# A change to a kernel

A Trainium2 kernel in raw Bass. Each change is traced through the code before it is run; then its result is given, and at the end why.

## The inputs

From the reference program:

~~~python
D_MODEL = 1024
BATCH = 1
SEQ = 1024
DEPTH = 1
DEC_BATCH = 1
DEC_SEQ = 64
PAST_LEN = 512
CHUNK = 64
EPS = 1e-6
BRANCH_W = D_MODEL // 2
GLA_HEADS = 4
GLA_DK = BRANCH_W // 8
GLA_DV = BRANCH_W // GLA_HEADS
GLA_LOWRANK = 16
GLA_TAU = 16.0
GDN_HEADS = 4
GDN_DK = BRANCH_W // GDN_HEADS
GDN_DV = BRANCH_W // GDN_HEADS
CONV_W = 4
S5_WIDTH = BRANCH_W
S5_GROUP = 16
S5_GROUPS = S5_WIDTH // S5_GROUP
S5_STATE = 64
GLA_QK = GLA_HEADS * GLA_DK
GLA_V = GLA_HEADS * GLA_DV
GDN_QK = GDN_HEADS * GDN_DK
GDN_V = GDN_HEADS * GDN_DV
GDN_CONV_CH = 2 * GDN_QK + GDN_V
IN_SIZES = (GLA_QK, GLA_QK, GLA_V, GLA_V, GLA_LOWRANK, GDN_CONV_CH, GDN_HEADS, GDN_HEADS, GDN_V, S5_WIDTH)
D_IN = 2 * GLA_QK + 2 * GLA_V + GLA_LOWRANK + GDN_CONV_CH + 2 * GDN_HEADS + GDN_V + S5_WIDTH
MOE_GROUPS = 4
EXPERTS_PER_GROUP = 4
N_EXPERTS = MOE_GROUPS * EXPERTS_PER_GROUP
TOP_K = 2
D_FF_EXPERT = D_MODEL // 4
kernel_name = 'hybrid_gla_gdn_s5_hmoe_streaming_step'
~~~

The reference program's inputs, by name, type and shape:

~~~text
x_prompt: float32 [1, 1024, 1024]
x_sample: float32 [1, 64, 1024]
c_prompt: float32 [1, 1024]
c_sample: float32 [1, 1024]
state_gla: float32 [1, 1, 4, 64, 128]
state_gdn: float32 [1, 1, 4, 128, 128]
cache_gdn_conv: float32 [1, 1, 3, 1536]
state_s5_re: float32 [1, 1, 32, 64]
state_s5_im: float32 [1, 1, 32, 64]
norm1_w: float32 [1, 1024]
norm2_w: float32 [1, 1024]
final_norm_w: float32 [1024]
w_ada: float32 [1, 1024, 6144]
b_ada: float32 [1, 6144]
w_in: float32 [1, 1024, 4120]
w_alpha_up: float32 [1, 16, 256]
b_alpha: float32 [1, 256]
gla_norm_w: float32 [1, 128]
conv_w: float32 [1, 4, 1536]
gdn_a_log: float32 [1, 4]
gdn_dt_bias: float32 [1, 4]
gdn_norm_w: float32 [1, 128]
s5_a_re: float32 [1, 32, 64]
s5_a_im: float32 [1, 32, 64]
s5_log_dt: float32 [1, 32]
s5_b_re: float32 [1, 32, 64, 16]
s5_b_im: float32 [1, 32, 64, 16]
s5_c_re: float32 [1, 32, 16, 64]
s5_c_im: float32 [1, 32, 16, 64]
s5_d: float32 [1, 512]
w_glu: float32 [1, 512, 512]
b_glu: float32 [1, 512]
w_br_a: float32 [1, 512, 1024]
w_br_b: float32 [1, 512, 1024]
w_br_c: float32 [1, 512, 1024]
w_gate: float32 [1, 1024, 3072]
b_gate: float32 [1, 3072]
w_out: float32 [1, 1024, 1024]
w_route_group: float32 [1, 1024, 4]
b_route_group: float32 [1, 4]
w_route_expert: float32 [1, 1024, 16]
b_route_expert: float32 [1, 16]
w_exp_gate: float32 [1, 16, 1024, 256]
w_exp_up: float32 [1, 16, 1024, 256]
w_exp_down: float32 [1, 16, 256, 1024]
~~~

## The kernel

This version passes the check below. Parts that the changes do not touch are left out, as marked.

~~~python
from contextlib import ExitStack
import numpy as np
import concourse.bass as bass
import concourse.mybir as mybir
F32 = mybir.dt.float32
I32 = mybir.dt.int32
U32 = mybir.dt.uint32
ALU = mybir.AluOpType
ACT = mybir.ActivationFunctionType
AX = mybir.AxisListType
P = 128
D = 1024
KD = D // P
SEQ = 1024
DEC = 64
TOK = SEQ + DEC
# ... lines 17 to 20 left out
BR = D // 2
KB = BR // P
HEADS = 4
GDK = 64
DV = 128
# ... lines 26 to 30 left out
GROUPS = 32
# ... lines 32 to 35 left out
NBP = SEQ // LB
NBS = DEC // LB
NB = NBP + NBS
# ... lines 39 to 54 left out
def stage_front(nc, g, d, out):
    with ExitStack() as ctx:
        def sb(name, shape, dt=F32):
            return ctx.enter_context(nc.sbuf_tensor("fr_" + name, shape, dt))
        def sem(name):
            return ctx.enter_context(nc.semaphore("fr_" + name))
        def flat(t):
            return t[:].rearrange("p a b -> p (a b)")
        END_S, END_P = NB, NB + 1
        y_cols = sb("y_cols", [P, GROUPS, NB])
        before = sb("before", [P, 2, PAIRS, NB + 2])
# ... lines 66 to 69 left out
        c_silu = sb("c_silu", [P, KD, 2])
        ends = sb("ends", [P, 2, 2, PAIRS])
        whole = sb("whole_turns", [P, PAIRS], I32)
        mix_space = g.mix[:].rearrange("p k t -> p (k t)")
        u_space = g.branch[:].rearrange("p k t -> p (k t)")
        y_space = y_cols[:].rearrange("p g b -> p (g b)")
# ... lines 76 to 81 left out
        def x_tile(i):
            return mix_space[:, D * i:D * i + D] if i < NT - 1 else y_space[:, 0:D]
# ... lines 84 to 88 left out
        u_chan = mix_space[:, KB * TOK:2 * KB * TOK].rearrange("p (k l b) -> p k l b", k=KB, l=LB)
        u_cols = u_space.rearrange("p (g b) -> p g b", b=NB)
        b_nat = t_space[0:16, 0:4 * D].rearrange("p (r x) -> p r x", r=2)
        c_nat = b_space[:, 0:512].rearrange("p (r t s) -> p r t s", r=2, t=4)
        mod_rows = s_space[0:2, 0:4 * 512].rearrange("p (c n) -> p c n", c=4)
        late_rows = b_space[0:98, 0:2 * 512].rearrange("p (j n) -> p j n", j=2)
        end_rows = b_space[0:64, 2048:2048 + P]
# ... lines 96 to 102 stand in the diff
        def carve(n):
            used[0] += n
            return small[:, used[0] - n:used[0]]
        rows_s5 = carve(P)[0:80]
# ... lines 107 to 129 left out
        ssq_done = sem("ssq_done")
# ... lines 131 to 166 left out
        v_done = sem("v_done")
        state_placed = sem("state_placed")
        scan = sem("scan")
        gate_in = [sem(f"gate_in{b}") for b in range(2)]
        gate_psum = sem("gate_psum")
        gate_done = sem("gate_done")
# ... lines 173 to 178 stand in the diff
        y_done = sem("y_done")
        y_stored = [sem(f"y_stored{b}") for b in range(2)]
        y_in = sem("y_in")
        ends_done = sem("ends_done")
# ... lines 183 to 185 left out
        ps = [ctx.enter_context(nc.psum_tensor(f"fr_ps{b}", [P, 512], F32)) for b in range(8)]
        block = ctx.enter_context(nc.Block())
        w_ada = rows_view(d["w_ada"][0])
        gate_view = rows_view(d["w_gate"][0])
        MOD = [(32 * (c % 4), c // 4) for c in range(8)]
# ... lines 191 to 197 stand in the diff
        table_tmp = glu_space[:, 512:512 + 4 * PAIRS * 8].rearrange("p (q a j) -> p q a j", q=4, a=PAIRS)
        block_pow = glu_space[:, 1024:1024 + 3 * PAIRS * (SEG + 1)].rearrange("p (r a j) -> p r a j", r=3, a=PAIRS)
        seg_step = glu_space[:, 1856:1856 + 4 * PAIRS].rearrange("p (s r a) -> p s r a", s=2, r=2)
        share = [glu_space[:, 512 * q:512 * q + 512].rearrange("p (r a j) -> p r a j", r=2, a=PAIRS) for q in range(2)]
        carry = b_space[:, 3072:3072 + 2 * PAIRS * (NSEG - 1)].rearrange("p (r a s) -> p r a s", r=2, a=PAIRS)
        @block.sync
        def _(sp):
# ... lines 205 to 210 left out
            sp.dma_start(x_tile(NT - 1)[0:DEC], d["x_sample"][0]).then_inc(x_in[NT - 1], 16)
            for k in range(KD):
                if k >= NSLAB:
                    sp.wait_ge(slab_used, k - NSLAB + 1)
                sp.dma_start(slabs[k % NSLAB], w_ada[:, k, 0:2 * D]).then_inc(slab_in[k % NSLAB], 16)
            sp.dma_start(w_u, rows_view(d["w_in"][0])[:, :, COL["u"]:COL["u"] + BR]).then_inc(w_u_in, 16)
            sp.dma_start(w_gate[:, 0], gate_view[:, :, 2 * D:2 * D + P]).then_inc(gate_in[0], 16)
            for ct in range(KB):
                sp.wait_ge(u_out, 3 * ct + 3)
                sp.dma_start(g.u_dram[P * ct:P * ct + P], u_chan[:, ct]).then_inc(u_stored, 16)
            sp.wait_ge(u_stored, 16 * KB)
            for l in range(LB):
                sp.dma_start(u_cols[GC * l:GC * l + GC], g.u_dram[:, l].rearrange("(g c) b -> c g b", c=GC)).then_inc(u_cols_in, 16)
            sp.dma_start(late_bias, d["b_ada"][:, 2 * D:6 * D]).then_inc(late_bias_in, 16)
# ... lines 225 to 234 stand in the diff
            late(4)
            late(5)
            late(6)
            late(7)
# ... lines 239 to 242 left out
            sp.wait_ge(late_done, 8)
            for j in range(4):
                sp.dma_start(g.mod_dram[:, 2 * D:6 * D].rearrange("w (b c) -> w b c", c=512)[:, j::4], late_rows[32 * j:32 * j + 2]).then_inc(late_stored, 16)
            for half in range(2):
                groups = slice(GROUPS // 2 * half, GROUPS // 2 * half + GROUPS // 2)
                rows = slice(BR // 2 * half, BR // 2 * half + BR // 2)
                sp.wait_ge(y_done, len(ROUNDS) * (half + 1))
                for l in range(LB):
                    sp.dma_start(g.y_dram[rows, l].rearrange("(g c) b -> c g b", c=GC), y_cols[GC * l:GC * l + GC, groups]).then_inc(y_stored[half], 16)
            sp.wait_ge(y_psum, 2 * len(ROUNDS))
            for half in range(2):
                sp.wait_ge(y_stored[half], 16 * LB)
                for ct in range(2 * half, 2 * half + 2):
# ... lines 256 to 262 left out
            sp.wait_ge(y_in, 16 * KB)
            sp.wait_ge(ends_stored, 64)
        @block.gpsimd
        def _(pool):
# ... lines 267 to 282 left out
            steps = [(t, slice(0, P), slice(0, P), 1.0) for t in (g.ones, g.upto, g.after)]
            steps += [(g.row_sel, slice(0, P), slice(0, 2 * P), 0.0)]
            steps += [(g.row_sel, slice(0, 64), slice(0, P), 1.0), (g.row_sel, slice(64, P), slice(P, 2 * P), 1.0)]
# ... lines 286 to 308 left out
        def _(pe):
# ... lines 310 to 317 left out
            def modulation(k):
                pe.wait_ge(slab_in[k % NSLAB], 16 * (k // NSLAB + 1))
                for c in range(4):
                    row, bank = MOD[c]
# ... lines 322 to 345 left out
            for h in range(2):
                for r in range(2):
                    for t in range(4):
                        last = nc.tensor.matmul(ps[3][ST * h:ST * h + ST, 256 * r + 64 * t:256 * r + 64 * t + 64], c_nat[:, r, t], picks[:, h],
                                                start=r == 0 and t == 0, stop=r == 1 and t == 3, skip_group_check=True)
# ... lines 351 to 361 left out
            for q in range(3 * KB):
# ... lines 363 to 380 left out
            for q in range(8):
# ... lines 382 to 384 left out
                for a in range(4):
                    pair, h = 4 * (q // 2) + a, q % 2
                    rows = slice(ST * h, ST * h + ST)
                    for r in range(2):
                        last = nc.tensor.matmul(lag_ps[:, a], b_pow[rows, r, pair, LB - 1, :], g.s5_c_pow[rows, r, pair, 0:LB, :],
                                                start=a == 0 and r == 0, stop=a == 3 and r == 1, skip_group_check=True)
# ... lines 391 to 406 left out
            for p in range(PAIRS):
                if p >= 4:
                    pe.wait_ge(v_done, p - 3)
                for r in range(2):
                    for h in range(2):
                        last = nc.tensor.matmul(ps[4 + p % 4][ST * h:ST * h + ST, NB * r:NB * r + NB],
                                                g.s5_b_cols[:, r, p, ST * h:ST * h + ST], u_cols[:, 2 * p + h],
                                                start=r == 0, stop=r == 1, skip_group_check=True)
                last.then_inc(v_psum, 1)
            def late(k):
                if k >= 0:
                    pe.wait_ge(late_in, 16 * (k + 1))
                for c in range(8):
                    row, bank = MOD[c]
# ... lines 421 to 429 stand in the diff
                if q == 0:
                    pe.wait_ge(v_done, PAIRS)
# ... lines 432 to 447 stand in the diff
                for a, p in enumerate(range(p0, p1)):
                    for r in range(2):
                        for h in range(2):
                            rows = slice(ST * h, ST * h + ST)
                            last = nc.tensor.matmul(banks[h][:, NB * a:NB * a + NB],
                                                    g.s5_c_pow[rows, r, p, 1:LB + 1, :].rearrange("p l c -> p (l c)"),
                                                    before[rows, r, p, 0:NB], start=False, stop=p == p1 - 1 and r == 1, skip_group_check=True)
                            if p == p1 - 1 and r == 1:
                                last.then_inc(y_psum, 1)
            for j in range(EARLY, KD):
                for n in range(3):
# ... lines 459 to 464 stand in the diff
            act.wait_ge(cols_mod_done, 1)
            nc.scalar.activation(c_silu[:].rearrange("p k w -> p w k"), cols_mod[:, 4 * KD:6 * KD].rearrange("p (w k) -> p w k", w=2), ACT.Silu).then_inc(silu_done, 1)
            def square(i):
                act.wait_ge(x_in[i], 16)
                if i == NT - 1:
                    act.wait_ge(pad_zero, 1)
                if i:
                    act.wait_ge(ssq_done, i)
                nc.scalar.activation(x_sq, x_tile(i), ACT.Square, accum_out=x_ssq[:, i:i + 1]).then_inc(ssq_done, 1)
                act.wait_ge(ssq_done, i + 1)
                nc.scalar.activation(x_std[:, i:i + 1], x_ssq[:, i:i + 1], ACT.Sqrt, scale=1.0 / D, bias=g.eps[:]).then_inc(std_done, 1)
            def unload(i):
                act.wait_ge(x_turned, i + 1)
                nc.scalar.activation(g.h[:, 0:4, P * i:P * i + P], ps[2 * (i % 2)][:].rearrange("p (k t) -> p k t", k=4), ACT.Copy).then_inc(raw_low, 1)
# ... lines 479 to 492 left out
            for c in range(2):
                row, bank = MOD[c]
                nc.scalar.activation(mod_rows[:, c], ps[6 + bank][row:row + 2, :], ACT.Copy).then_inc(mod_low, 1)
# ... lines 496 to 498 left out
            for a, b, who in SCALED:
                for k in range(1, KD, 2):
                    nc.scalar.activation(g.h[:, k, a:b], g.h[:, k, a:b], ACT.Identity, scale=norm_scale[:, k, who:who + 1],
                                         bias=mod_cols[:, k, who:who + 1]).then_inc(odd_done, 1)
            for q in range(3 * KB):
                ct, (at, width) = q // 3, BLOCK_PIECES[q % 3]
                act.wait_ge(u_psum, q + 1)
                nc.scalar.activation(u_chan[:, ct, :, at // LB:(at + width) // LB], ps[6 + q % 2][:, 0:width].rearrange("p (b l) -> p l b", l=LB),
                                     ACT.Copy).then_inc(u_out, 1)
            act.wait_ge(nat_turned, 1)
            for q in range(8):
                act.wait_ge(b_turned, q + 1)
                r, p = q // 4, 4 * (q % 4)
                nc.scalar.activation(g.s5_b_cols[:, r, p:p + 4, :], ps[q % 4][:].rearrange("p (a s) -> p a s", a=4), ACT.Copy).then_inc(b_cols_done, 1)
            def gates(j):
                for n, (at, width) in enumerate(PIECES):
                    act.wait_ge(gate_psum, 3 * j + n + 1)
                    nc.scalar.activation(g.mix[:, j, at:at + width], ps[n][:, 0:width], ACT.Sigmoid, bias=b_gate[:, j:j + 1]).then_inc(gate_done, 1)
                if j + 2 < KD:
                    act.dma_start(w_gate[:, j % 2], gate_view[:, :, 2 * D + P * (j + 2):2 * D + P * (j + 3)]).then_inc(gate_in[j % 2], 16)
            act.wait_ge(cols_mod_done, 1)
            gates(0)
            for p in range(PAIRS):
# ... lines 522 to 540 stand in the diff
        def _(dve):
            n = [0]
            def link(ins):
                n[0] += 1
                ins.then_inc(step, 1)
# ... lines 546 to 551 left out
            nc.vector.memset(x_tile(NT - 1)[DEC:P], 0.0).then_inc(pad_zero, 1)
# ... lines 553 to 586 left out
            for c in range(2, 4):
                row, bank = MOD[c]
                nc.vector.tensor_copy(mod_rows[:, c], ps[6 + bank][row:row + 2, :]).then_inc(mod_high, 1)
# ... lines 590 to 599 left out
            for a, b, who in SCALED:
                for k in range(0, KD, 2):
                    nc.vector.tensor_scalar(g.h[:, k, a:b], g.h[:, k, a:b], norm_scale[:, k, who:who + 1], mod_cols[:, k, who:who + 1],
# ... lines 603 to 727 left out
def stage_glu(nc, g, d):
    with ExitStack() as ctx:
# ... lines 730 to 737 left out
        ps = [ctx.enter_context(nc.psum_tensor(f"glu_ps{b}", [P, 512], F32)) for b in range(8)]
# ... lines 739 to 749 left out
        def _(pe):
            def gates(n):
                at, width = piece(n)
                for j in range(KB):
                    if n:
                        pe.wait_ge(gate_done, KB * (n - 1) + j + 1)
# ... lines 756 to 759 left out
            def project(n):
                at, width = piece(n)
                pe.wait_ge(done, KB * (n + 1))
# ... lines 763 to 779 left out
        def _(act):
            act.wait_ge(bias_loaded, 16)
            for n in range(3):
                at, width = piece(n)
                for j in range(KB):
                    act.wait_ge(psum, KB * n + j + 1)
                    if n:
                        act.wait_ge(done, KB * (n - 1) + j + 1)
                    nc.scalar.activation(gate[:, j, 0:width], ps[j][:, 0:width], ACT.Sigmoid, bias=bias[:, j:j + 1]).then_inc(gate_done, 1)
        @block.vector
        def _(dve):
            def glu(n):
                at, width = piece(n)
                dve.wait_ge(psum, KB * (n + 1))
                for j in range(KB):
                    dve.wait_ge(gate_done, KB * n + j + 1)
                    y = g.branch[:, j, at:at + width]
                    nc.vector.tensor_tensor(y, gate[:, j, 0:width], y, ALU.mult).then_inc(done, 1)
            def mix(n):
                l0, l1 = STRIPES[n]
                at, width = piece(n)
                for j in range(KD):
# ... lines 802 to 804 left out
                    nc.vector.tensor_tensor(to, to, ps[4 + q % 4][:, 0:width].rearrange("p (l b) -> p l b", b=NB), ALU.mult).then_inc(mixed, 1)
# ... lines 806 to 811 left out
QW = TOK // 4
# ... lines 813 to 822 left out
        self.bank = dict(zip(("x", "y", "z1", "z2"), banks))
        self.br_banks, self.raw, self.w_br, self.t, self.s, self.p1, self.v, self.sets = br_banks, raw, w_br, t, s, p1, v, sets
# ... lines 825 to 831 left out
        at = 2 * QW * r + QW * (int(name[2]) - 1)
# ... lines 833 to 859 left out
def pairs_tensor(nc, pe, g, m, group, r):
    R = ROUNDS_G * (group - 1) + r
# ... lines 862 to 864 left out
    for name, a, b, start in PRODUCTS:
# ... lines 866 to 875 left out
        for k in range(KH):
            last = nc.tensor.matmul(m.bank[name][:, 0:QW], m.weights(group, a, k), m.moving(g, r, b, k), start=start and k == 0, stop=k == KH - 1,
                                    skip_group_check=True)
# ... lines 879 to 884 left out
        at = 2 * QW * r + QW * quarter
# ... lines 886 to 888 left out
def pairs_scalar(nc, act, m, bias, group, r):
    R = ROUNDS_G * (group - 1) + r
# ... lines 891 to 893 left out
    nc.scalar.activation(m.p1, m.bank["x"][:, 0:QW], ACT.Copy).then_inc(m.p1_done, 1)
    for name, tile, quarter in OUTPUTS:
        to, j = m.out(R, name), 2 * group + tile
# ... lines 897 to 904 left out
        nc.scalar.activation(to, src, ACT.Sigmoid, bias=bias[:, j:j + 1]).then_inc(m.sig, 1)
def pairs_vector(nc, dve, g, m, group, r):
    R = ROUNDS_G * (group - 1) + r
    bank = {n: b[:, 0:QW] for n, b in m.bank.items()}
# ... lines 909 to 913 left out
    nc.vector.tensor_tensor(m.v, m.p1, bank["y"], ALU.add).then_inc(m.sums, 1)
# ... lines 915 to 927 left out
    for o, (name, tile, quarter) in enumerate(OUTPUTS):
        at, j = 2 * QW * r + QW * quarter, 2 * group + tile
        now, mix = m.out(R, name), g.mix[:, j, at:at + QW]
# ... lines 931 to 934 left out
        nc.vector.tensor_tensor(mix, mix, now, ALU.add).then_inc(m.add, 1)
def stage_gla(nc, g, d, out):
    with ExitStack() as ctx:
        def sb(name, shape, dt=F32):
            return ctx.enter_context(nc.sbuf_tensor(name, shape, dt))
        def sem(name):
            return ctx.enter_context(nc.semaphore("gla_" + name))
# ... lines 942 to 955 left out
        o_rows = work[:].rearrange("p (i c) -> p i c", i=NT)
# ... lines 957 to 965 left out
        o_sq = sb("gla_o_sq", [P, DV])
        ssq = sb("gla_ssq", [P, NT * HEADS])
# ... lines 968 to 974 left out
        o_psum, o_done, ssq_done, std_done, rstd_done, gated, o_turned, branch_done, stored, step = (sem(n) for n in (
# ... lines 976 to 980 left out
        ps = [ctx.enter_context(nc.psum_tensor(f"gla_ps{b}", [P, 512], F32)) for b in range(8)]
# ... lines 982 to 989 left out
        m = Pairs(sem, gate_ps + (ps[2],), br_ps + (ps[3],),
# ... lines 991 to 996 left out
                  p1=parts[8], v=parts[9], sets=(parts[0:4], parts[4:8]))
# ... lines 998 to 1010 left out
        def _(sp):
# ... lines 1012 to 1037 left out
            for who, chunks in enumerate((CHUNKS - 1, CHUNKS)):
                sp.wait_ge(state_done, chunks)
                sp.dma_start(out["gla"][who][0, 0].rearrange("(a h) s v -> (h s) a v", h=2), state[who][:]).then_inc(stored, 16)
# ... lines 1041 to 1062 left out
        def _(pool):
# ... lines 1064 to 1067 left out
            nc.gpsimd.memset(g.gla_qk[:, :, TOK:TP], 0.0).then_inc(pads, 1)
# ... lines 1069 to 1071 left out
            nc.gpsimd.memset(pre[:, :, TOK:TP], 0.0).then_inc(pads, 1)
# ... lines 1073 to 1075 left out
        def _(act):
            def unload_in(q):
# ... lines 1078 to 1085 left out
                nc.scalar.activation(dst, src, ACT.Silu if kind == "v" and n else ACT.Copy).then_inc(in_done, 1)
# ... lines 1087 to 1111 left out
            act.wait_ge(q_done, 1)
            nc.scalar.activation(expo, pre, ACT.Exp, scale=-1.0 / TAU).then_inc(exp_done, 1)
            for q in range(nc_ + 6, nc_ + len(ROWS)):
                unload_in(q)
# ... lines 1116 to 1129 stand in the diff
                    act.wait_ge(ds_psum, 2 * (i - 1))
                nc.scalar.activation(k_rows[:, i % 2], ps[i % 2][:, 0:2 * P], ACT.Copy).then_inc(k_rows_done, 1)
                if i:
                    unload_o(i - 1)
            unload_o(NT - 1)
            act.wait_ge(ssq_done, NT * HEADS)
            nc.scalar.activation(std[:], ssq[:], ACT.Sqrt, scale=1.0 / DV, bias=g.eps[:]).then_inc(std_done, 1)
# ... lines 1137 to 1145 left out
            for i in range(NT):
                n = P if i < NT - 1 else DEC
                act.wait_ge(o_turned, i + 1)
                nc.scalar.activation(g.branch[:, :, P * i:P * i + n], ps[i % 4][:].rearrange("p (h t) -> p h t", h=HEADS)[:, :, 0:n],
                                     ACT.Copy, scale=norm_col[:, 0:1]).then_inc(branch_done, 1)
# ... lines 1151 to 1155 left out
        def _(dve):
# ... lines 1157 to 1170 left out
            for i in range(NT):
                for half in range(2):
                    dve.wait_ge(att_psum, 2 * i + half + 1)
                    if i >= 2 and half == 0:
                        dve.wait_ge(o_psum, i - 1)
                    nc.vector.tensor_tensor(att[:, i % 2, half::2], pair_of(ps[2 + half]), g.upto[:].unsqueeze(1).broadcast_to([P, 2, P]),
                                            ALU.mult).then_inc(att_done, 1)
                for c in chunks_of(i):
# ... lines 1179 to 1193 left out
                    for a in range(2):
                        last = nc.vector.scalar_tensor_tensor(s[:, a], ps[4 + c][:, DV * a:DV * a + DV], factors[:, 2, a, n:n + 1], s[:, a],
# ... lines 1196 to 1200 left out
            dve.wait_ge(o_done, 2 * NT)
            for i in range(NT):
# ... lines 1203 to 1206 left out
                last.then_inc(gated, 1)
            dve.wait_ge(o_psum, NT)
            pairs_sums_of_h(nc, dve, g, m)
            dve.wait_ge(gated, NT)
            pairs_sums_of_weights(nc, dve, m, 1)
            for j in range(2):
                for n, (at, width) in enumerate(PIECES):
# ... lines 1214 to 1216 left out
                    mix, gate = g.mix[:, j, at:at + width], merge_gate[n][:, 0:width]
                    nc.vector.tensor_tensor(gate, gate, br_ps[n][:, 0:width], ALU.mult).then_inc(merge_added, 1)
                    dve.wait_ge(merge_added, q + 1)
                    nc.vector.tensor_tensor(mix, mix, gate, ALU.add).then_inc(merge_done, 1)
# ... lines 1221 to 1225 left out
        def _(pe):
            def product(q):
# ... lines 1228 to 1233 left out
                for k in range(KD):
                    if kind == "a":
                        at, width = PIECES[n]
                        rows = slice(32 * (k % 4), 32 * (k % 4) + 32)
                        last = nc.tensor.matmul(ps[q % 4][rows, 0:width], w_aa[:, k], g.h[:, k, at:at + width], start=k < 4, stop=k >= KD - 4,
                                                skip_group_check=True)
# ... lines 1240 to 1264 left out
            for i in range(NT):
# ... lines 1266 to 1293 left out
                if i:
                    pe.wait_ge(o_done, 2 * i)
                for h in range(HEADS):
                    a, half = h // 2, h % 2
                    nc.tensor.matmul(ps[6 + half][:, DV * a:DV * a + DV], att[:, b, h], g.gla_v[:, i, DV * h:DV * h + DV],
                                     start=a == 0, stop=False, skip_group_check=True)
                for c in chunks_of(i):
                    pe.wait_ge(mid_done, 2 * i + c + 1)
                    for h in range(HEADS):
                        a, half = h // 2, h % 2
# ... lines 1304 to 1329 left out
            pe.wait_ge(o_done, 2 * NT)
            gate_piece(0, 0, 2)
            for i in range(NT):
                n = P if i < NT - 1 else DEC
                pe.wait_ge(gated, i + 1)
# ... lines 1335 to 1348 left out
def stage_gdn_in(nc, g, d, out):
    with ExitStack() as ctx:
        def sb(name, shape, dt=F32):
            return ctx.enter_context(nc.sbuf_tensor("cv_" + name, shape, dt))
        def sem(name):
            return ctx.enter_context(nc.semaphore("cv_" + name))
# ... lines 1355 to 1384 left out
        ps = [ctx.enter_context(nc.psum_tensor(f"cv_ps{b}", [P, 512], F32)) for b in range(8)]
# ... lines 1386 to 1391 left out
        m = Pairs(sem, ps[0:2] + [ps[2], ps[3]], (),
# ... lines 1393 to 1395 left out
                  p1=g.gdn_spare[:], v=g.gdn_spare[:], sets=())
# ... lines 1397 to 1486 left out
        def _(pe):
# ... lines 1488 to 1534 left out
            def pair_products(group, r):
                R = 2 * (group - 1) + r
# ... lines 1537 to 1540 left out
                for name, a, b, start in PRODUCTS:
# ... lines 1542 to 1550 left out
                    for k in range(KH):
                        last = nc.tensor.matmul(m.bank[name][:, 0:QW], m.weights(group, a, k), m.moving(g, r, b, k), start=start and k == 0, stop=k == KH - 1,
                                                skip_group_check=True)
# ... lines 1554 to 1741 left out
def stage_gdn(nc, g, d, out):
    with ExitStack() as ctx:
        def sb(name, shape=(P, HEADS, P)):
            return ctx.enter_context(nc.sbuf_tensor("gd_" + name, list(shape), F32))
        def sem(name):
            return ctx.enter_context(nc.semaphore("gd_" + name))
# ... lines 1748 to 1780 left out
        S = {n: sem(n) for n in names}
        ps = [ctx.enter_context(nc.psum_tensor(f"gd_ps{b}", [P, HEADS, P], F32)) for b in range(8)]
# ... lines 1783 to 1845 left out
        def _(act):
            def squares(i):
                n = P if i < NT - 1 else DEC
                act.wait_ge(S["o_out"], i + 1)
                for h in range(HEADS):
# ... lines 1851 to 1853 left out
                    nc.scalar.activation(square[0:n], g.gdn_v[0:n, i, DV * h:DV * h + DV], ACT.Square,
                                         accum_out=g.gdn_ssq[0:n, q:q + 1]).then_inc(S["ssq"], 1)
# ... lines 1856 to 2007 left out
        def _(pe):
            def product(bank, lhs, rhs, done):
                for h in range(HEADS):
                    last = nc.tensor.matmul(ps[bank][:, h], lhs(h), rhs(h), start=h == 0, stop=h == HEADS - 1,
                                            skip_group_check=True)
                last.then_inc(S[done], 1)
            def corners(to, lhs, rhs, done, start=True, cs=(0, 1)):
                for h in range(HEADS):
                    for c in cs:
                        last = nc.tensor.matmul(to[rows(c), h], lhs(h, c), rhs(h, c), start=start and h == 0, stop=h == HEADS - 1,
                                                skip_group_check=True)
# ... lines 2019 to 2025 left out
            def gate(i, q):
# ... lines 2027 to 2033 left out
                for k in range(*SHARES[share]):
                    last = nc.tensor.matmul(gate_ps[:, 0:width], w_gate[:, c % 2, k], g.h[:, k, at:at + width], start=k == 0, stop=k == KD - 1,
                                            skip_group_check=True)
# ... lines 2037 to 2175 left out
def stage_out_merge(nc, g, d):
    with ExitStack() as ctx:
        def sb(name, shape):
            return ctx.enter_context(nc.sbuf_tensor("go_" + name, shape, F32))
        def sem(name):
            return ctx.enter_context(nc.semaphore("go_" + name))
        sums_space = sb("sums", [P, 4 * KH * P + KD * QW])
        ssq = g.gdn_ssq
# ... lines 2184 to 2196 left out
        ps = [ctx.enter_context(nc.psum_tensor(f"go_ps{b}", [P, 512], F32)) for b in range(8)]
        gate_ps, br_ps, turn_ps = ps[0:3], ps[3:6], ps[3:8]
        TURNS = len(turn_ps)
        rows = g.gdn_v[:].rearrange("p i c -> p (i c)")
        parts = [rows[:, 2 * KD * P + QW * q:2 * KD * P + QW * q + QW] for q in range(9)]
        t_spaces = [sums_space[:, 4 * KH * P:], g.rows_space[:, 0:KD * QW], g.rows_space[:, KD * QW:2 * KD * QW], g.rows_space[:, 2 * KD * QW:3 * KD * QW]]
        m = Pairs(sem, gate_ps + [ps[6]], br_ps + [ps[7]],
# ... lines 2204 to 2208 left out
                  p1=mix_gate[0][:, 0:QW], v=parts[8], sets=(parts[0:4], parts[4:8]))
# ... lines 2210 to 2215 left out
        def _(sp):
# ... lines 2217 to 2244 left out
            for j, chunk in enumerate((2, 4, 3)):
                for who in range(2):
                    sp.dma_start(g.mod_rows[:, j, who], g.mod_dram[who:who + 1, D * chunk:D * chunk + D].broadcast_to([P, D])).then_inc(g.rows_loaded, 16)
# ... lines 2248 to 2308 left out
        def _(act):
# ... lines 2310 to 2316 left out
            nc.scalar.activation(std[:], ssq[:], ACT.Sqrt, scale=1.0 / DV, bias=g.eps[:]).then_inc(std_done, 1)
# ... lines 2318 to 2327 left out
        def _(dve):
            nc.vector.tensor_tensor(ssq[:], ssq[:], q_unit, ALU.mult).then_inc(scaled, 1)
            dve.wait_ge(scaled, 1)
            nc.vector.tensor_tensor(ssq[:], ssq[:], q_unit, ALU.mult).then_inc(scaled, 1)
# ... lines 2332 to 2336 left out
            for i in range(NT):
                n = P if i < NT - 1 else DEC
                o = g.gdn_v[0:n, i].rearrange("p (h v) -> p h v", h=HEADS)
                nc.vector.tensor_tensor(o, o, std[0:n, HEADS * i:HEADS * i + HEADS].unsqueeze(2).broadcast_to([n, HEADS, DV]), ALU.mult).then_inc(normed, 1)
            dve.wait_ge(norm_loaded, 16)
            dve.wait_ge(gate_done, KB)
# ... lines 2343 to 2350 left out
            for j in range(2):
                for n, (at, width) in enumerate(PIECES):
# ... lines 2353 to 2355 left out
                    mix, now = g.mix[:, j, at:at + width], mix_gate[n][:, 0:width]
                    nc.vector.tensor_tensor(now, now, br_ps[n][:, 0:width], ALU.mult).then_inc(added, 1)
                    dve.wait_ge(added, q + 1)
                    nc.vector.tensor_tensor(mix, mix, now, ALU.add).then_inc(mixed, 1)
# ... lines 2360 to 2381 left out
def stage_project(nc, g, d):
    with ExitStack() as ctx:
        def sb(name, shape):
            return ctx.enter_context(nc.sbuf_tensor("pj_" + name, shape, F32))
        def sem(name):
            return (g.kept if name in SOFTWARE_DMA else ctx).enter_context(nc.semaphore("pj_" + name))
        w, rows, norm_row, w_route, b_route = g.w_out, g.mod_rows, g.norm_row, g.w_route, g.b_route
# ... lines 2389 to 2392 left out
        branch_sum = sb("branch_sum", [P, 2, D])
        t_sums = sb("t_sums", [P, 4, KH, 512])
        p1 = sb("p1", [P, 512])
        ssq = sb("ssq", [P, NT])
# ... lines 2397 to 2399 left out
        S = {n: sem(n) for n in ("pads scale added ssq std rstd scaled h2 stored0 stored1 stored2 "
                                 "proj_psum gated turned h2t logit_psum logit_out logit_turned made set_up picked "
                         "prod p1_done sums t_step s_step").split()}
        S.update(w_loaded=g.w_out_loaded, rows_loaded=g.rows_loaded, route_loaded=g.route_loaded)
        x_loaded = [sem(f"x_tile{i}") for i in range(NT)]
        stored = [S["stored0"], S["stored1"], S["stored2"]]
        ps = [ctx.enter_context(nc.psum_tensor(f"pj_ps{b}", [P, 512], F32)) for b in range(8)]
        block = ctx.enter_context(nc.Block())
        x1 = tiles_of(g.h)
        bank = {n: ps[b] for b, n in enumerate(("x", "y", "z1", "z2"))}
        s_sums = [g.mix[:, KH * (q % 2):KH * (q % 2) + KH, P * (q // 2):P * (q // 2) + P] for q in range(4)]
# ... lines 2411 to 2413 left out
        def tokens_of(i, half):
            return g.mix[:, KH * (half - 1):KH * half, P * i:P * i + P]
        @block.sync
        def _(sp):
            for i in range(NT - 1):
                sp.dma_start(x1[:, i, :], d["x_prompt"][0, P * i:P * i + P, :]).then_inc(x_loaded[i], 16)
            sp.dma_start(x1[0:DEC, NT - 1, :], d["x_sample"][0]).then_inc(x_loaded[NT - 1], 16)
            for i in range(NT):
                n = P if i < NT - 1 else DEC
# ... lines 2423 to 2435 left out
            nc.gpsimd.iota(place_i[:], pattern=[[1, P]], base=0, channel_multiplier=0).then_inc(S["made"], 1)
        @block.tensor
        def _(pe):
            def plain(i):
# ... lines 2440 to 2445 stand in the diff
                                                start=k == 0, stop=k == KD - 1)
                    last.then_inc(S["proj_psum"], 1)
            def stationary(pair, name, k):
                if name[0] == "s":
# ... lines 2450 to 2455 left out
            def products(pair, part):
                for name, a, b, start in PRODUCTS[part]:
# ... lines 2458 to 2461 left out
                    if start:
                        if pair == 0:
                            pe.wait_ge(S["gated"], {"x": 1, "y": 2, "z1": 3, "z2": 4}[name])
                        elif name == "x":
                            pe.wait_ge(S["gated"], 4 * pair + 2)
# ... lines 2467 to 2472 left out
                    for k in range(KH):
                        last = nc.tensor.matmul(bank[name][:], stationary(pair, a, k), moving(b, k), start=start and k == 0, stop=k == KH - 1,
                                                skip_group_check=True)
                    last.then_inc(S["prod"], 1)
            def project(i):
                if i in PLAIN:
                    plain(i)
                else:
                    products(i // 2 - 1, slice(0, 4) if i % 2 == 0 else slice(4, 7))
            def turn_logits(i):
                if i == 0:
                    pe.wait_ge(S["picked"], 1)
                return nc.tensor.matmul(ps[7][:, NL * i:NL * i + NL], logits[:, i % 2], g.pick[:, 0:NL], start=i == 0, stop=i == NT - 1, skip_group_check=True)
# ... lines 2486 to 2489 left out
            for i in range(NT):
# ... lines 2491 to 2501 left out
                for k in range(KD):
                    at = LIST * (k % 4)
                    last = nc.tensor.matmul(ps[6][at:at + LIST, 0:P], w_route[:, k], h2t[:, i % 2, k], start=k < 4, stop=k >= KD - 4,
                                            skip_group_check=True)
# ... lines 2506 to 2511 left out
        def _(dve):
            def sums_of_tokens(pair):
                one, two = ([tokens_of(i, half) for half in (1, 2)] for i in PAIR_TILES[pair])
                s1, s2, s3, s4 = s_sums
                if pair == 0:
                    dve.wait_ge(S["proj_psum"], 4)
# ... lines 2518 to 2536 left out
            def add_pair(pair):
                first, base, done = 4 + 4 * pair, 5 * pair, 7 * pair
                gate_row = [rows[:, 0, 0, 512 * c:512 * c + 512] for c in range(2)]
                to = [[branch_sum[:, t, 512 * c:512 * c + 512] for c in range(2)] for t in range(2)]
# ... lines 2541 to 2543 left out
                nc.vector.tensor_tensor(p1[:], p1[:], bank["y"][:], ALU.add).then_inc(S["sums"], 1)
                dve.wait_ge(S["sums"], base + 1)
                dve.wait_ge(S["prod"], done + 4)
                nc.vector.tensor_tensor(to[1][1], p1[:], bank["z1"][:], ALU.add).then_inc(S["sums"], 1)
# ... lines 2548 to 2554 left out
                nc.vector.tensor_tensor(to[0][0], bank["x"][:], gate_row[0], ALU.mult).then_inc(S["gated"], 2)
                dve.wait_ge(S["prod"], done + 6)
                nc.vector.tensor_tensor(to[0][1], p1[:], bank["z1"][:], ALU.add).then_inc(S["sums"], 1)
                dve.wait_ge(S["sums"], base + 4)
                nc.vector.tensor_tensor(to[0][1], to[0][1], gate_row[1], ALU.mult).then_inc(S["gated"], 1)
                dve.wait_ge(S["gated"], first + 3)
                add_x(2 * pair + 2)
                dve.wait_ge(S["prod"], done + 7)
                nc.vector.tensor_tensor(to[1][0], p1[:], bank["z2"][:], ALU.add).then_inc(S["sums"], 1)
                dve.wait_ge(S["sums"], base + 5)
                nc.vector.tensor_tensor(to[1][0], to[1][0], gate_row[0], ALU.mult).then_inc(S["gated"], 1)
                if pair + 1 < len(PAIR_TILES):
                    sums_of_tokens(pair + 1)
                dve.wait_ge(S["gated"], first + 4)
# ... lines 2569 to 2583 left out
            for who in range(2):
                nc.vector.scalar_tensor_tensor(rows[:, 1, who], rows[:, 1, who], 1.0, norm_row[:], ALU.add, ALU.mult).then_inc(S["scale"], 1)
# ... lines 2586 to 2591 left out
            def add_x(i):
                n = P if i < NT - 1 else DEC
                dve.wait_ge(x_loaded[i], 16)
                nc.vector.tensor_tensor(x1[0:n, i], x1[0:n, i], branch_sum[0:n, i % 2], ALU.add).then_inc(S["added"], 1)
            def add_branches(i):
                n, who = (P, 0) if i < NT - 1 else (DEC, 1)
# ... lines 2598 to 2604 stand in the diff
                who = 0 if i < NT - 1 else 1
                dve.wait_ge(S["std"], i + 1)
                nc.vector.reciprocal(rstd[:, i:i + 1], std[:, i:i + 1]).then_inc(S["rstd"], 1)
                dve.wait_ge(S["rstd"], i + 1)
# ... lines 2609 to 2612 left out
                nc.vector.scalar_tensor_tensor(h2[:, i % 3], x1[:, i], rstd[:, i:i + 1], rows[:, 1, who], ALU.mult, ALU.mult).then_inc(S["scaled"], 1)
                dve.wait_ge(S["scaled"], i + 1)
                nc.vector.tensor_tensor(h2[:, i % 3], h2[:, i % 3], rows[:, 2, who], ALU.add).then_inc(S["h2"], 1)
# ... lines 2616 to 2633 left out
        def _(act):
            def unload(i):
                for c in range(2):
# ... lines 2637 to 2639 left out
                    nc.scalar.activation(h2t[:, i % 2, 4 * c:4 * c + 4], ps[4 + c][:].rearrange("p (k t) -> p k t", k=4), ACT.Copy).then_inc(S["h2t"], 1)
            def square(i):
# ... lines 2642 to 2645 left out
                nc.scalar.activation(h2[:, i % 3], x1[:, i], ACT.Square, accum_out=ssq[:, i:i + 1]).then_inc(S["ssq"], 1)
                act.wait_ge(S["ssq"], i + 1)
                nc.scalar.activation(std[:, i:i + 1], ssq[:, i:i + 1], ACT.Sqrt, scale=1.0 / D, bias=g.eps[:]).then_inc(S["std"], 1)
            square(0)
            square(1)
            for pair, (one, two) in enumerate(PAIR_TILES):
# ... lines 2652 to 2654 left out
                nc.scalar.activation(p1[:], bank["x"][:], ACT.Copy).then_inc(S["p1_done"], 1)
# ... lines 2656 to 2663 left out
def stage_route(nc, g, d):
    with ExitStack() as ctx:
        def sb(name, shape, dt=F32):
            return ctx.enter_context(nc.sbuf_tensor("rt_" + name, shape, dt))
        def sem(name):
            return (g.kept if name in SOFTWARE_DMA else ctx).enter_context(nc.semaphore("rt_" + name))
        before, place, token, count, rank, reset, pick = g.not_before, g.place, g.token, g.count, g.rank, g.reset, g.pick
        at_i = sb("at_i", [P, 2, 2, NT], I32)
        at = sb("at", [P, 2, 2, NT])
# ... lines 2673 to 2702 left out
        S = {n: sem(n) for n in "step number exp_done psum hot summed listing_out listed rows_known weights_hot weights_summed weights_out weights_listed".split()}
        ps = [ctx.enter_context(nc.psum_tensor(f"rt_ps{b}", [P, 512], F32)) for b in range(6)]
# ... lines 2705 to 2722 left out
        def _(pe):
# ... lines 2724 to 2727 left out
            def sum_list(to, tiles):
                for q in range(2 * NT):
# ... lines 2730 to 2733 left out
                    last = nc.tensor.matmul(to[at:at + LIST, 0:P], tiles[0:n, k, i], row_hot[0:n, k, i], start=q < 3, stop=q >= 2 * NT - 3,
                                            skip_group_check=True)
# ... lines 2736 to 2836 left out
def stage_experts(nc, g, d, out):
    with ExitStack() as ctx:
        def sb(name, shape):
            return ctx.enter_context(nc.sbuf_tensor("ex_" + name, shape, F32))
        def sem(name):
            return (g.kept if name in SOFTWARE_DMA else ctx).enter_context(nc.semaphore("ex_" + name))
# ... lines 2843 to 2850 left out
        S = {n: sem(n) for n in ("stored low_turned high_turned xt_out gate_psum up_psum silu inner inner_turned inner_t "
                                 "down_psum y_out in_copied_act in_copied_dve down_copied gain_diff y_gain final_loaded half_added added ssq std rstd out_ready out_stored").split()}
        rows_in = [sem(f"rows_in{i}") for i in range(NT)]
        x1 = tiles_of(g.h)
        rows = [g.ring[:, i // 3, 2 * D * (i % 3):2 * D * (i % 3) + 2 * D].rearrange("p (k c) -> p k c", k=2) for i in range(NT)]
# ... lines 2856 to 2859 left out
        ssq, std, rstd = (g.row_sel[:, a:a + NT] for a in (64, 80, 96))
        ps = [ctx.enter_context(nc.psum_tensor(f"ex_ps{b}", [P, 512], F32)) for b in range(8)]
# ... lines 2862 to 2868 left out
        def _(sp):
            for who in range(2):
                sp.dma_start(g.gain[:, who], g.mod_dram[who:who + 1, 5 * D:6 * D].broadcast_to([P, D])).then_inc(g.gains_loaded, 16)
# ... lines 2872 to 2898 left out
        def _(pe):
# ... lines 2900 to 2910 left out
            def gate_up(s, place):
# ... lines 2912 to 2916 left out
                for f, (bank, done) in enumerate(((gate_ps, "gate_psum"), (up_ps, "up_psum"))):
                    for k in range(KD):
                        own = g.ring[:, place, FF * (2 * k + f):FF * (2 * k + f) + FF].rearrange("p r f -> p (r f)")
                        nc.tensor.matmul(bank[A, 0:FF], xt[:, s % 2, k, A], own, start=k == 0, stop=k == KD - 1, skip_group_check=True)
                        last = nc.tensor.matmul(bank[B, 0:FF], xt[:, s % 2, k, B], lane_in[:, s % 2, k, f], start=k == 0, stop=k == KD - 1,
                                                skip_group_check=True)
# ... lines 2923 to 2999 left out
        def _(dve):
# ... lines 3001 to 3017 left out
            def rows_out(s):
                dve.wait_ge(S["y_gain"], s + 1)
                for c in range(2):
                    half = slice(512 * c, 512 * c + 512)
# ... lines 3022 to 3072 left out
def build(nc, d, out):
    g = Shared()
    out = dict(y=out[0:2], gla=(out[2], out[7]), gdn=(out[3], out[8]), conv=(out[4], out[9]), s5=(out[5:7], out[10:12]))
    with ExitStack() as ctx:
# ... lines 3077 to 3091 left out
        g.after = sb("after", [P, P])
# ... lines 3093 to 3101 left out
        g.mix = sb("mix", [P, KD, TOK], mixes)
        branches = ctx.enter_context(ExitStack())
        g.branch = sb("branch", [P, KB, TOK], branches)
        with ExitStack() as tables:
# ... lines 3106 to 3117 left out
            late = ctx.enter_context(ExitStack())
# ... lines 3119 to 3204 left out
~~~

## The check

Each version is built for the chip and then run in the instruction-level simulator with its race detector on. The run must end, and the outputs must be finite and agree with the reference within bounds. A version can fail by a data race, a semaphore race, a deadlock, NaN or inf, wrong values, a read of memory that it has not written, or a refusal by the build. The simulator fills memory that was never written with NaN and refuses most reads of bytes that still belong to an earlier tile. The race detector takes semaphore waits and drains, with what follows from them, as order. Queue order serves between TensorE's matmuls and transposes, except in the row-tile case below; on another engine it does not order a compute instruction's write after an earlier compute instruction's read, whatever the distance. It also counts as data races, when nothing orders them, two engines on one PSUM bank and 32-partition quadrant, reads included; two matmuls from different row tiles of one tiling mode into one bank and quadrant; and two Pool instructions in which different Q7 cores both read or both write the same 16 partitions, the cores being counted from each operand's start partition. A wait on an engine's compute instruction covers its earlier compute instructions. Most reads of SBUF or PSUM bytes last written under another tensor's name are refused, padding included.

## Change 1, to the kernel above

~~~diff
--- before.py
+++ after.py
@@ -96,7 +96,7 @@
         b_pow = y_space[:, 0:4096].rearrange("p (r a l c) -> p r a l c", r=2, a=PAIRS, l=LB)
         tmp = s_space[:, 0:4096].rearrange("p (q r a x) -> p q r a x", q=2, r=2, a=PAIRS)
         lags = br_space[0:GC, 0:4096].rearrange("p (g l c) -> p g l c", g=GROUPS, l=LB)
-        late_slab = y_space[:, 0:4 * D]
+        late_slab = lambda k: mix_space[:, KB * TOK:KB * TOK + 4 * D] if k in (1, 3, 5) else y_space[:, 0:4 * D]
         late_bias = mix_space[0:1, KB * TOK:KB * TOK + 4 * D]
         small = w_gate[:, 1].rearrange("p k c -> p (k c)")
         used = [0]
@@ -173,6 +173,7 @@
         late_bias_in = sem("late_bias_in")
         late_in = sem("late_in")
         late_used = sem("late_used")
+        bias_used = sem("bias_used")
         late_done = sem("late_done")
         late_stored = sem("late_stored")
         y_psum = sem("y_psum")
@@ -191,7 +192,8 @@
         SCALED = [(0, 368, 0), (368, 728, 0), (728, SEQ, 0), (SEQ, TOK, 1)]
         READY = [1, 2, 4]
         ROUNDS = [(0, 3), (3, 6), (6, 8), (8, 11), (11, 14), (14, 16)]
-        EARLY = 6
+        EARLY = 5
+        y_banks = (3, 6, 7)
         SEG = 16
         NSEG = NBP // SEG
         SCANNED = 3 * (SEG - 1) + 2 + 3 * (NSEG - 2) + 4 * (NSEG - 1) + 3
@@ -225,10 +227,13 @@
             sp.wait_ge(tables_done, 1)
             sp.dma_start(w_gate[:, 1], gate_view[:, :, 2 * D + P:2 * D + 2 * P]).then_inc(gate_in[1], 16)
             sp.wait_ge(lag_psum, 8)
-            sp.dma_start(late_slab, w_ada[:, 0, 2 * D:6 * D]).then_inc(late_in, 16)
+            sp.dma_start(late_slab(0), w_ada[:, 0, 2 * D:6 * D]).then_inc(late_in, 16)
             def late(k):
-                sp.wait_ge(late_used, k)
-                sp.dma_start(late_slab, w_ada[:, k, 2 * D:6 * D]).then_inc(late_in, 16)
+                if k == 1:
+                    sp.wait_ge(bias_used, 1)
+                else:
+                    sp.wait_ge(late_used, k if k == KD - 1 else k - 1)
+                sp.dma_start(late_slab(k), w_ada[:, k, 2 * D:6 * D]).then_inc(late_in, 16)
             late(1)
             late(2)
             late(3)
@@ -421,9 +426,9 @@
                     if k < 0:
                         w, rhs = g.ones[0:1, 0:2], late_bias[:, 512 * c:512 * c + 512]
                     else:
-                        w, rhs = c_silu[:, k], late_slab[:, 512 * c:512 * c + 512]
+                        w, rhs = c_silu[:, k], late_slab(k)[:, 512 * c:512 * c + 512]
                     last = nc.tensor.matmul(ps[4 + bank][row:row + 2, :], w, rhs, start=k < 0, stop=k == KD - 1, skip_group_check=True)
-                last.then_inc(late_used, 1) if k >= 0 else None
+                last.then_inc(late_used if k >= 0 else bias_used, 1)
             pieces = [(j, n) for j in range(1, EARLY) for n in range(3)]
             for q, (j, n) in enumerate(pieces):
                 gate(j, n)
@@ -432,16 +437,15 @@
                     pe.wait_ge(late_bias_in, 16)
                     pe.wait_ge(masks_done, 1)
                     late(-1)
-                if q % 2 and q < 15 or q == 14:
-                    late(q // 2)
+                if q % 3:
+                    late(2 * (q // 3) + q % 3 - 1)
             pe.wait_ge(scan, SCANNED)
             pe.wait_ge(placed, 16 * LB)
-            pe.wait_ge(late_done, 8)
             for q, (p0, p1) in enumerate(ROUNDS):
-                if q >= 2:
-                    pe.wait_ge(y_done, 2 * (q - 1))
-                banks = ps[4 + 2 * (q % 2)], ps[5 + 2 * (q % 2)]
+                banks = [ps[y_banks[(2 * q + h) % 3]] for h in range(2)]
                 for h in range(2):
+                    if 2 * q + h >= 3:
+                        pe.wait_ge(y_done, 2 * q + h - 2)
                     for a, p in enumerate(range(p0, p1)):
                         nc.tensor.matmul(banks[h][:, NB * a:NB * a + NB], g.s5_toeplitz[:, 2 * p + h].rearrange("p l c -> p (l c)"),
                                          u_cols[:, 2 * p + h], start=a == 0, stop=False, skip_group_check=True)
@@ -459,6 +463,7 @@
                     gate(j, n)
                 if j == EARLY:
                     pe.wait_ge(ends_done, 4)
+                    pe.wait_ge(y_done, 2 * len(ROUNDS))
                     nc.tensor.transpose(ps[3][0:64, 0:P], ends[:].rearrange("p w r a -> p (w r a)"), g.ident[:]).then_inc(ends_turned, 1)
         @block.scalar
         def _(act):
@@ -522,19 +527,21 @@
                 act.wait_ge(v_psum, p + 1)
                 nc.scalar.activation(before[:, :, p, 1:NB + 1], ps[4 + p % 4][:, 0:2 * NB].rearrange("p (r n) -> p r n", r=2), ACT.Copy).then_inc(v_done, 1)
             for j in range(1, EARLY):
+                if j == KB:
+                    act.wait_ge(late_used, KD - 2)
                 gates(j)
             act.wait_ge(late_used, KD)
-            for c in range(8):
-                row, bank = MOD[c]
-                nc.scalar.activation(late_rows[row:row + 2, bank], ps[4 + bank][row:row + 2, :], ACT.Copy).then_inc(late_done, 1)
             for q, (p0, p1) in enumerate(ROUNDS):
                 for h in range(2):
                     act.wait_ge(y_psum, 2 * q + h + 1)
-                    nc.scalar.activation(y_cols[:, 2 * p0 + h:2 * p1:2], ps[4 + 2 * (q % 2) + h][:, 0:NB * (p1 - p0)].rearrange("p (a b) -> p a b", b=NB),
+                    nc.scalar.activation(y_cols[:, 2 * p0 + h:2 * p1:2], ps[y_banks[(2 * q + h) % 3]][:, 0:NB * (p1 - p0)].rearrange("p (a b) -> p a b", b=NB),
                                          ACT.Gelu_apprx_tanh).then_inc(y_done, 1)
             for j in range(EARLY, KD):
                 gates(j)
                 if j == EARLY:
+                    for c in range(8):
+                        row, bank = MOD[c]
+                        nc.scalar.activation(late_rows[row:row + 2, bank], ps[4 + bank][row:row + 2, :], ACT.Copy).then_inc(late_done, 1)
                     act.wait_ge(ends_turned, 1)
                     nc.scalar.activation(end_rows, ps[3][0:64, 0:P], ACT.Copy).then_inc(end_rows_done, 1)
         @block.vector
@@ -1116,14 +1123,14 @@
             def unload_o(i):
                 act.wait_ge(o_psum, i + 1)
                 for half in range(2):
-                    for a in range(2):
-                        h = 2 * a + half
-                        if i or half or a:
-                            act.wait_ge(ssq_done, HEADS * i + 2 * half + a)
-                        nc.scalar.activation(o_sq[:], ps[6 + half][:, DV * a:DV * a + DV], ACT.Square,
-                                             accum_out=ssq[:, HEADS * i + h:HEADS * i + h + 1]).then_inc(ssq_done, 1)
                     nc.scalar.activation(o_rows[:, i].rearrange("p (a h v) -> p h a v", a=2, h=2)[:, half], pair_of(ps[6 + half]),
                                          ACT.Copy).then_inc(o_done, 1)
+                act.wait_ge(o_done, 2 * i + 2)
+                for h in range(HEADS):
+                    if i or h:
+                        act.wait_ge(ssq_done, HEADS * i + h)
+                    nc.scalar.activation(o_sq[:], o_rows[:, i, DV * h:DV * h + DV], ACT.Square,
+                                         accum_out=ssq[:, HEADS * i + h:HEADS * i + h + 1]).then_inc(ssq_done, 1)
             for i in range(NT):
                 act.wait_ge(k_turned, i + 1)
                 if i >= 2:
@@ -2440,6 +2447,13 @@
                 n = P if i < NT - 1 else DEC
                 if i == NT - 1:
                     pe.wait_ge(S["gated"], 2 * (NT - 1) - 2)
+                    for k in range(KD):
+                        for c in range(2):
+                            last = nc.tensor.matmul(ps[c][n * c:n * c + n], g.mix[:, k, P * i:P * i + n], w[:, k, 512 * c:512 * c + 512],
+                                                    start=k == 0, stop=k == KD - 1, skip_group_check=True)
+                            if k == KD - 1:
+                                last.then_inc(S["proj_psum"], 1)
+                    return
                 for c in range(2):
                     for k in range(KD):
                         last = nc.tensor.matmul(ps[2 * (i % 2) + c][0:n], g.mix[:, k, P * i:P * i + n], w[:, k, 512 * c:512 * c + 512],
@@ -2598,7 +2612,8 @@
                 for c in range(2):
                     half = slice(512 * c, 512 * c + 512)
                     dve.wait_ge(S["proj_psum"], 2 * PLAIN.index(i) + c + 1)
-                    nc.vector.tensor_tensor(branch_sum[0:n, i % 2, half], ps[2 * (i % 2) + c][0:n], rows[0:n, 0, who, half], ALU.mult).then_inc(S["gated"], 1)
+                    at = slice(DEC * c, DEC * c + DEC) if who else slice(0, P)
+                    nc.vector.tensor_tensor(branch_sum[0:n, i % 2, half], ps[2 * (i % 2) + c][at], rows[at, 0, who, half], ALU.mult).then_inc(S["gated"], 1)
                 dve.wait_ge(S["gated"], 2 * i + 2)
                 add_x(i)
             def normalise(i):
~~~

### Trace

1. Hunks, in order.
 - `late_slab` becomes a function: k = 1, 3, 5 go to `mix_space[:, 4352:8448]`, the rest to `y_space[:, 0:4096]`.
 - New semaphore `bias_used`.
 - `EARLY` goes from 6 to 5; `y_banks = (3, 6, 7)`.
 - SP `late(k)`: k = 1 waits on `bias_used`, 2..6 on `late_used` k-1, 7 on `late_used` 7.
 - PE `late`: the slab is chosen by k, and `bias_used` is incremented for k = -1.
 - PE schedule: late products at `q % 3` nonzero, y rounds over three banks, `late_done` wait removed, `y_done` wait added before the `ends` transpose.
 - ACT: a wait before `gates(4)`, y unloads from three banks, late rows copied after `gates(5)`.
 - GLA `unload_o`: copies first, then squares from `o_rows`.
 - Projection: the last tile's halves go to partitions 0-63 of `ps[0]` and 64-127 of `ps[1]`; DVE reads with `at`.

2. Slab addresses: is a slab overwritten before its reader is done?
 - The mix slab covers 4352..8447 of 8704 columns. It overlaps `u_chan` and `late_bias`.
 - SP passed `sp.wait_ge(u_stored, 16 * KB)`, so `u_chan` has been read out. k = 1 waits for `bias_used`, incremented by the last bias matmul, so `late_bias` has been consumed.
 - k = 2 waits `late_used` 1 (slab 0 read), k = 3 waits 2 (slab 1 read), k = 4 waits 3, k = 5 waits 4, k = 6 waits 5 (slab 4 read), k = 7 waits 7 (slab 6 read, same place).
 - Every overwrite is ordered after the reads of its own slot.

3. Now the filling side. Does the wait for a slab show that this particular slab has landed?
 - Every load increments one semaphore: `sp.dma_start(late_slab(k), ...).then_inc(late_in, 16)`. The reader is `pe.wait_ge(late_in, 16 * (k + 1))`.
 - In the old code, `sp.wait_ge(late_used, k)` held load k until PE had consumed slab k-1, hence after load k-1 had completed. Only one load was ever open.
 - First trips of the new code: SP issues load 0 once `lag_psum` reaches 8. It then waits for `bias_used` 1. PE reaches that increment at q == 0 in `late(-1)`, whose waits are `v_done`, `late_bias_in` and `masks_done`; the guard `if k >= 0` skips `late_in`. Nothing there depends on load 0.
 - So load 1 may be issued with load 0 still moving. At q = 1, PE `late(0)` waits for `late_in` 16. Load 0 contributes 16 and load 1 contributes 16, with no order between them.

4. Could both loads being issued from SP close this? The Trainium skill's DMA page says completion is not FIFO per issuing engine. It also says that with two DMAs in flight on one semaphore, a wait for 16·(k+1) can pass before DMA k has fully landed, because the later one's engine completions fill the count. It names one semaphore per in-flight slot as the rule.
 - Both loads are [128, 4096], so each spreads over 16 engines. Value 16 can be, for example, 10 from load 0 and 6 from load 1.
 - A middle trip repeats it. Load 2 waits only `late_used` 1, meaning slab 0 was read; load 1 may be open. PE then waits for 32 in `late(1)`, which loads 1 and 2 can both feed. Load 3 needs `late_used` 2, and load 2 may still be open.
 - The last trip is clean: load 7 waits for `late_used` 7, so load 6 has been consumed.
 - Finding: waits at 16, 32, 48, 64, 80 and 96 can be met by different increments. The reads of the slabs behind those waits lose their order as well.

5. Deadlock in the new schedule? PE has 12 pieces, q = 0..11. Late products: q = 1, 2 give k = 0, 1; q = 4, 5 give 2, 3; q = 7, 8 give 4, 5; q = 10, 11 give 6, 7. All eight run.
 - ACT waits `late_used` 6 before `gates(4)`. PE reaches it at q = 8, after the pieces of j = 3 were started at q = 6..8, and ACT's earlier gates do not need it. `gates(4)` writes mix from column 4352, and by then slabs 1, 3 and 5 have been read. No cycle is visible here.

6. Y rounds. Let m = 2q + h; bank is `y_banks[m % 3]`.
 - m = 0, 1, 2 need no unload. m = 3 waits `y_done` 1, m = 11 waits 9, which is the unload of m = 8 in the same bank. PE and ACT use the same index.
 - The V products left banks 6 and 7 before `pe.wait_ge(v_done, PAIRS)`. Late rows stay in banks 4 and 5, which the rounds no longer use, so their copy after `gates(5)` meets no printed writer.
 - ACT writes `y_cols` only after `late_used` 8, when the last slab in `y_space` is read. The transpose into `ps[3]` waits `y_done` 12. SP still waits for `late_done` 8 before storing `late_rows`.

7. `unload_o`. Head h = 2a + half lands at `o_rows` offset DV·h, matching the squares' slice. ACT waits `o_done` 2i + 2 before reading its own copies, and `ssq_done` waits count 4i + h, total NT·HEADS. PE's `o_done` 2i wait still covers the PSUM reads, since the squares no longer touch PSUM. The later in-place gating lines are left out.

8. Projection, i = 8, n = 64. c = 0 writes `ps[0][0:64]`, c = 1 writes `ps[1][64:128]`; separate banks, so each `start` clears only its own region. `proj_psum` still rises once per half, c = 0 first.
 - DVE reads PSUM partitions 64-127 with `rows[64:128]`, one SBUF tensor input. Rows were broadcast to all 128 partitions by `broadcast_to([P, D])`, so the bytes are there under that name. The output starts at partition 0; the Trainium skill states no bar to that.

9. Weighing. Slot reuse, bank rotation, the GLA reorder and the split tile hold in the printed lines. The fault is that `late_in` stayed a single counter while two slab loads became able to be open at once. It is present from load 1 onward and does not need unlucky timing to be reported as an ambiguous wait. The unordered slab read is its consequence and ranks behind it. The forecast is a semaphore race on `late_in`.

Verdict before the run: it fails with a semaphore race (chance of passing: 8 in 100).

### Result

The version failed with a semaphore race.

~~~text
SemaphoreRace: SP (I-102) increments semaphore 186:fr_late_in from 16 to 32 and is not ordered after PE (I-774)'s wait for it >= 16, which can be met by SP (I-100) (incremented it to 16) and also by this update: on hardware the wait may pass after either.
~~~

## Trying a fix

Steps 3 and 4 found this fault. SP (I-100) is slab load 0, which brings `late_in` to 16. SP (I-102) is load 1, which takes it from 16 to 32. PE (I-774) is the wait for 16 in `late(0)`. Two semaphores chosen by `k % 2` suffice.

~~~diff
--- before.py
+++ after.py
@@ -172,5 +172,5 @@
         gate_done = sem("gate_done")
         late_bias_in = sem("late_bias_in")
-        late_in = sem("late_in")
+        late_in = [sem(f"late_in{b}") for b in range(2)]
         late_used = sem("late_used")
         bias_used = sem("bias_used")
@@ -228,5 +228,5 @@
             sp.dma_start(w_gate[:, 1], gate_view[:, :, 2 * D + P:2 * D + 2 * P]).then_inc(gate_in[1], 16)
             sp.wait_ge(lag_psum, 8)
-            sp.dma_start(late_slab(0), w_ada[:, 0, 2 * D:6 * D]).then_inc(late_in, 16)
+            sp.dma_start(late_slab(0), w_ada[:, 0, 2 * D:6 * D]).then_inc(late_in[0], 16)
             def late(k):
                 if k == 1:
@@ -234,5 +234,5 @@
                 else:
                     sp.wait_ge(late_used, k if k == KD - 1 else k - 1)
-                sp.dma_start(late_slab(k), w_ada[:, k, 2 * D:6 * D]).then_inc(late_in, 16)
+                sp.dma_start(late_slab(k), w_ada[:, k, 2 * D:6 * D]).then_inc(late_in[k % 2], 16)
             late(1)
             late(2)
@@ -421,5 +421,5 @@
             def late(k):
                 if k >= 0:
-                    pe.wait_ge(late_in, 16 * (k + 1))
+                    pe.wait_ge(late_in[k % 2], 16 * (k // 2 + 1))
                 for c in range(8):
                     row, bank = MOD[c]
~~~

Loads 2 to 6 wait for `late_used` k-1, so slab k-2, the previous user of the same semaphore, was waited for and read first. Load 7 waits for 7, which covers load 5. Each semaphore then has one open load, and its counts run 16, 32, 48, 64. One more semaphore is needed. The main risk is a second fault in left-out lines, such as another use of `late_in` or the order between the GLA squares and the in-place gating. Chance of passing: 80 in 100.

The patched version passed the check.

The pass confirms that separate counters for even and odd slabs end the race and that no second fault shows in the simulator; it was not run on a chip. The patch cures the fault. It adds no wait, so the overlap of loads and the rest of the change are kept. The change's other hunks passed only together, so none is proven alone, and the printed lines show no other place to mend.

## Why change 1 failed

The deciding rule is in the Trainium skill's DMA page: two DMAs in flight on one semaphore can satisfy a wait before the first has landed. By that page a chip could multiply by stale slab bytes (not run). Before the change, `sp.wait_ge(late_used, k)` protected the same PE wait, because load k was issued only after slab k-1 had been consumed.

The trace in hindsight. The forecast of the trace was right. Steps 3 and 4 decided it, and the list of ambiguous waits recounts correctly as 16, 32, 48, 64, 80 and 96. The message names only the first; the later five rest on the same code.

The patched version leaves the slab addresses, the twelve-piece schedule, the three y banks, the GLA reorder and the split last tile as they were. Its pass therefore settles the doubts of steps 2 and 5 to 8 for the simulator only. Step 7 left the later gating lines open because they are not printed.

To carry over. When a change lets a second DMA load start before the first one's consumer has passed its wait, check that no wait on a shared completion semaphore counts only some of the loads that can be open together. A wait for the total of all of them is safe; a wait for one of them needs its own semaphore or an order between the loads. Separate buffers alone do not keep the count unambiguous.
